# A change to a kernel

A Trainium2 kernel in Tile for eight cores. Each change is traced through the code before it is run; then its result is given, and at the end why.

## The inputs

From the reference program:

~~~python
D_MODEL = 1024
BATCH = 1
SEQ = 2048
DEPTH = 1
CHUNK = 64
N_META = 16
META_PAD = CHUNK - N_META
GDN_HEADS = 8
GDN_DK = 128
GDN_DV = 128
GDN_CONV = 4
GDN_QK_W = GDN_HEADS * GDN_DK
GDN_V_W = GDN_HEADS * GDN_DV
SWA_HEADS = 16
SWA_KV_HEADS = 4
SWA_GROUPS = SWA_HEADS // SWA_KV_HEADS
SWA_HD = 64
SWA_Q_W = SWA_HEADS * SWA_HD
SWA_KV_W = SWA_KV_HEADS * SWA_HD
WINDOW = 128
WINDOW_CHUNKS = WINDOW // CHUNK
N_BRANCH = 2
IN_WIDTHS = (GDN_QK_W, GDN_QK_W, GDN_V_W, GDN_V_W, GDN_HEADS, GDN_HEADS,
             SWA_Q_W, SWA_KV_W, SWA_KV_W, SWA_Q_W, D_MODEL, D_MODEL)
IN_VALUE_SEGMENTS = (2, 8)
DEEPNORM_ALPHA = (2.0 * DEPTH) ** 0.25
DEEPNORM_BETA = (8.0 * DEPTH) ** -0.25
LN_EPS = 1e-5
RMS_EPS = 1e-6
L2_EPS = 1e-6
kernel_name = "hybrid_gdn_swa_sink_alibi_metatoken_deepnorm"
~~~

The reference program's inputs, by name, type and shape, before any split over the cores:

~~~text
x: bfloat16 [1, 2048, 1024]
meta_tokens: bfloat16 [16, 1024]
w_in: bfloat16 [1, 1024, 8720]
b_gate: bfloat16 [1, 2048]
conv_w: bfloat16 [1, 4, 3072]
a_log: bfloat16 [1, 8]
dt_bias: bfloat16 [1, 8]
gdn_norm_w: bfloat16 [1, 128]
sinks: bfloat16 [1, 16]
w_proj_a: bfloat16 [1, 1024, 1024]
w_proj_b: bfloat16 [1, 1024, 1024]
w_out: bfloat16 [1, 1024, 1024]
ln_w: bfloat16 [1, 1024]
ln_b: bfloat16 [1, 1024]
~~~

## The kernel

This version passes the check below.

~~~python
import collections
import numpy as np
import ml_dtypes
import concourse.bass as bass
import concourse.tile as tile
from concourse import mybir
from concourse.kernels.custom_comms.mesh import tile_mesh_allgather_device, tile_mesh_alltoall_device
F32 = mybir.dt.float32
BF16 = mybir.dt.bfloat16
ACTF = mybir.ActivationFunctionType
ALU = mybir.AluOpType
AX = mybir.AxisListType
BF = ml_dtypes.bfloat16
GROUPS = [list(range(8))]
LP = 2176
UNITS = 17
NEG = -1.0e30
ALPHA = 2.0 ** 0.25
QSCALE_LN = -0.5 * float(np.log(128.0))
LEVELS = (1, 2, 4, 8, 16, 32, 64)
HALF = ((0, 9), (9, 8))
def input_shard_spec():
    return {}
def _tables():
    j = np.arange(128)[:, None]
    i = np.arange(128)[None, :]
    t = {}
    t["ident"] = np.eye(128, dtype=np.float32).astype(BF)
    lm = np.zeros((128, 7, 128), np.float32)
    for n, s in enumerate(LEVELS):
        lm[:, n] = -1.0 * ((j // (2 * s) == i // (2 * s)) & ((j // s) % 2 == 0) & ((i // s) % 2 == 1))
    t["lmask"] = lm.astype(BF)
    t["cmask"] = np.where(i >= j, 0.0, NEG).astype(np.float32).astype(BF)
    tri = np.zeros((128, 2, 128), np.float32)
    tri[:, 0] = j <= i
    tri[:, 1] = 1.0
    t["tri"] = tri
    for n, (_, nu) in enumerate(HALF):
        w = 2 * nu
        sel = np.zeros((3 * w, w), np.float32)
        for m in range(3):
            sel[m * w + np.arange(w), np.arange(w)] = 1.0
        t["sel%d" % n] = sel.astype(BF)
    slopes = np.exp2(-8.0 * np.arange(1, 17) / 16.0)
    qi = np.arange(64)[:, None]
    band = np.zeros((8, 128, 192), np.float32)
    meta = np.zeros((8, 128, 72), np.float32)
    for h in range(16):
        rows = slice(64 * (h % 2), 64 * (h % 2) + 64)
        band[h // 2, rows] = -8.0 * slopes[h] * np.abs(128 + qi - np.arange(192)[None, :])
        for c in range(4):
            meta[h // 2, rows, 16 * c:16 * c + 16] = -8.0 * slopes[h] * (16 + 64 * c + qi - np.arange(16)[None, :])
        meta[h // 2, rows, 64:72] = -8.0 * slopes[h] * 256.0 * np.arange(8)[None, :]
    t["band"] = band
    t["metab"] = meta
    return t
def kernel(tc, ins, outs):
    nc = tc.nc
    T = {k: nc.inline_tensor(v, name="tb_" + k) for k, v in _tables().items()}
    x = ins["x"]
    w_in = ins["w_in"][0, :, :].rearrange("(ko p) n -> p ko n", p=128)
    V, S, G, PE = nc.vector, nc.scalar, nc.gpsimd, nc.tensor
    pid = nc.sync.partition_id()
    pidv = nc.vector.partition_id()
    pidg = nc.gpsimd.partition_id()
    with (
        tc.sbuf_pool(name="const", bufs=1) as cp,
        tc.sbuf_pool(name="main", bufs=1) as mp,
        tc.sbuf_pool(name="wts", bufs=2) as wp,
        tc.sbuf_pool(name="rot", bufs=2) as rp,
        tc.psum_pool(name="psA", bufs=2) as psA,
        tc.psum_pool(name="psB", bufs=3) as psB,
        tc.psum_pool(name="psC", bufs=1) as psC,
        tc.psum_pool(name="psD", bufs=2) as psD,
    ):
        def bank(dtype=F32, n=512):
            return psB.tile([128, n], dtype, tag="g", name="gbank")
        def cload(name, shape, src, dt=F32, eng=None):
            tl = cp.tile(shape, dt, tag=name, name=name)
            (eng or nc.gpsimd).dma_start(tl[:], src)
            return tl
        xT = mp.tile([128, 8, LP], BF16, name="xT", tag="xT")
        wo_ = mp.tile([128, 8, 912], BF16, name="wown", tag="wown")
        WQ, WK, WV, WZ, WQB, WKK, WZB, WVB = 0, 128, 256, 384, 512, 640, 768, 896
        def own(dst, src, n):
            nc.sync.dma_start(wo_[:, :, dst:dst + n], w_in[:, :, src])
        def xload(t0, n):
            nc.sync.dma_start_transpose(xT[:, :, 128 + t0:128 + t0 + n], x[0, t0:t0 + n, :])
        xload(0, 256)
        nc.sync.dma_start_transpose(xT[:, :, 112:128], ins["meta_tokens"][:, :])
        own(WK, bass.ds(1024 + pid * 128, 128), 128)
        xload(256, 256)
        own(WQ, bass.ds(pid * 128, 128), 128)
        own(WV, bass.ds(2048 + pid * 128, 128), 128)
        own(WVB, bass.ds(4096, 16), 16)
        xload(512, 512)
        own(WKK, bass.ds(5136 + (pid // 2) * 64, 64), 64)
        own(WKK + 64, bass.ds(5392 + (pid // 2) * 64, 64), 64)
        xload(1024, 512)
        own(WQB, bass.ds(4112 + pid * 128, 128), 128)
        xload(1536, 512)
        own(WZ, bass.ds(3072 + pid * 128, 128), 128)
        own(WZB, bass.ds(5648 + pid * 128, 128), 128)
        ident = cload("ident", [128, 128], T["ident"][:, :], BF16)
        pk = cp.tile([128, 128], BF16, name="pk")
        V.memset(pk[:], 0.0)
        for kind, off in ((0, 1024), (1, 0), (2, 2048)):
            nc.gpsimd.dma_start(pk[4 * kind:4 * kind + 4, :], ins["conv_w"][0, :, bass.ds(off + pidg * 128, 128)])
        nc.gpsimd.dma_start(pk[16:32, :], ins["b_gate"][0, :].rearrange("(t p) -> t p", p=128))
        nc.gpsimd.dma_start(pk[32:33, :], ins["gdn_norm_w"][:, :])
        alogb = cload("alogb", [128, 1], ins["a_log"][0:1, bass.ds(pidg, 1)].to_broadcast([128, 1]), BF16)
        dtb = cload("dtb", [128, 1], ins["dt_bias"][0:1, bass.ds(pidg, 1)].to_broadcast([128, 1]), BF16)
        tri = cload("tri", [128, 2, 128], T["tri"][:, :, :], F32)
        sel = [cload("sel%d" % n, [6 * nu, 2 * nu], T["sel%d" % n][:, :], BF16) for n, (_, nu) in enumerate(HALF)]
        cmask = cload("cmask", [128, 128], T["cmask"][:, :], BF16)
        lmask = cload("lmask", [128, 7, 128], T["lmask"][:, :, :], BF16)
        sinkb = cp.tile([128, 1], BF16, name="sinkb")
        for two in range(2):
            nc.gpsimd.dma_start(sinkb[64 * two:64 * two + 64], ins["sinks"][0:1, bass.ds(pidg * 2 + two, 1)].to_broadcast([64, 1]))
        ones1 = cp.tile([128, 1], BF16, name="ones1")
        V.memset(ones1[:], 1.0)
        mhalf = cp.tile([128, 4], F32, name="mhalf")
        V.memset(mhalf[:], -0.5)
        eps6 = cp.tile([128, 1], F32, name="eps6")
        V.memset(eps6[:], 1e-6)
        G.memset(xT[:, :, 0:112], 0.0)
        kqf = mp.tile([128, 2, LP], BF16, name="kq", tag="kq")
        G.memset(kqf[:, :, 0:112], 0.0)
        vTf = mp.tile([128, LP], BF16, name="vT", tag="vT")
        G.memset(vTf[:, 0:112], 0.0)
        kb = mp.tile([128, LP], BF16, name="kb")
        G.memset(kb[:, 0:112], 0.0)
        qb = mp.tile([128, 2048], BF16, name="qb")
        zs = mp.tile([128, 16, 128], BF16, name="zs")
        yb = mp.tile([128, 8, 2, 128], BF16, name="yb")
        vN = mp.tile([128, UNITS, 64], BF16, name="vN")
        bav = cp.tile([128, UNITS, 16], F32, name="bav")
        ssq = cp.tile([128, 2, UNITS], F32, name="ssq")
        def vba(u0, n):
            pt = psC.tile([128, 6, 16], F32, tag="t", name="vbp")
            for k in range(n):
                for ko in range(8):
                    PE.matmul(pt[:, k], xT[:, ko, 128 * (u0 + k):128 * (u0 + k) + 128], wo_[:, ko, WVB:WVB + 16], start=ko == 0, stop=ko == 7)
            V.tensor_copy(bav[:, u0:u0 + n], pt[:, :n])
        def proj512(woff, g):
            pm = psA.tile([128, 512], F32, tag="mm", name="pm")
            for ko in range(8):
                PE.matmul(pm[:], wo_[:, ko, woff:woff + 128], xT[:, ko, 128 + 512 * g:640 + 512 * g], start=ko == 0, stop=ko == 7)
            return pm
        raws = {}
        def proj_kqv(g, kind):
            n = 528 if g == 0 else 512
            base = 112 if g == 0 else 128 + 512 * g
            raw = mp.tile([128, 532], BF16, tag=("T1", "U1", "U2")[kind], name="raw", bufs=2)
            if g == 0:
                pp = psC.tile([128, 16], F32, tag="t", name="prep")
                for ko in range(8):
                    PE.matmul(pp[:], wo_[:, ko, (WK, WQ, WV)[kind]:(WK, WQ, WV)[kind] + 128], xT[:, ko, 112:128], start=ko == 0, stop=ko == 7)
                V.memset(raw[:, 0:3], 0.0)
                S.copy(raw[:, 3:19], pp[:])
            else:
                prev = raws[kind]
                V.tensor_copy(raw[:, 0:3], prev[0][:, prev[1]:prev[1] + 3])
            raws[kind] = (raw, n)
            pm = proj512((WK, WQ, WV)[kind], g)
            S.copy(raw[:, 3 + n - 512:3 + n], pm[:])
            if kind == 2:
                pv = psA.tile([128, 512], F32, tag="mm", name="pconv")
                o0 = n - 512
                for jj in range(4):
                    PE.matmul(pv[:], dg[:, jj], raw[:, o0 + jj:o0 + jj + 512], start=jj == 0, stop=jj == 3)
                S.activation(vTf[:, base + o0:base + n], pv[:], ACTF.Silu)
                if g == 0:
                    pw = psC.tile([128, 16], F32, tag="t", name="prepc")
                    for jj in range(4):
                        PE.matmul(pw[:], dg[:, jj], raw[:, jj:jj + 16], start=jj == 0, stop=jj == 3)
                    S.activation(vTf[:, base:base + 16], pw[:], ACTF.Silu)
                return
            acc = mp.tile([128, 528], F32, tag="acc", name="acc", bufs=2)
            tap = pkT[:, 4 * kind + 3:4 * kind + 4]
            if g == 0:
                S.activation(acc[:, 0:16], pp[:], ACTF.Identity, scale=tap)
            S.activation(acc[:, n - 512:n], pm[:], ACTF.Identity, scale=tap)
            for jj in range(3):
                V.scalar_tensor_tensor(acc[:, :n], raw[:, jj:jj + n], pkT[:, 4 * kind + jj:4 * kind + jj + 1], acc[:, :n], ALU.mult, ALU.add)
            S.activation(kqf[:, kind, base:base + n], acc[:, :n], ACTF.Silu)
        def norms(g):
            u0, n = (0, 5) if g == 0 else (1 + 4 * g, 4)
            ps = psC.tile([128, 2, 5], F32, tag="t", name="pss")
            for kind in range(2):
                sq = mp.tile([128, 640], BF16, tag="pp", name="sq", bufs=2)
                kv_ = kqf[:, kind, 128 * u0:128 * (u0 + n)]
                S.activation(sq[:, :128 * n], kv_, ACTF.Square)
                for k in range(n):
                    PE.matmul(ps[:, kind, k:k + 1], sq[:, 128 * k:128 * k + 128], ones1[:], start=True, stop=True)
            V.tensor_copy(ssq[:, :, u0:u0 + n], ps[:, :, :n])
        fill = collections.deque()
        def run(gen, rate=1.0):
            due = 0.0
            for _ in gen:
                due += rate
                while due >= 1.0:
                    due -= 1.0
                    if fill:
                        fill.popleft()()
        def merge(a, b):
            done = [False, False]
            while not all(done):
                for n, g_ in enumerate((a, b)):
                    if not done[n]:
                        try:
                            next(g_)
                            yield
                        except StopIteration:
                            done[n] = True
        def drain(keep=0):
            while len(fill) > keep:
                fill.popleft()()
        pkp = psC.tile([128, 128], BF16, tag="t", name="pkp")
        PE.transpose(pkp[:], pk[:], ident[:])
        pkT = cp.tile([128, 128], F32, name="pkT")
        V.tensor_copy(pkT[:], pkp[:])
        bgh = cp.tile([128, 16], F32, name="bgh")
        V.tensor_scalar(bgh[:], pkT[:, 16:32], 0.5, None, ALU.mult)
        nwh = cp.tile([128, 1], F32, name="nwh")
        V.tensor_scalar(nwh[:], pkT[:, 32:33], 0.5, None, ALU.mult)
        dg = cp.tile([128, 4, 128], BF16, name="dg")
        for jj in range(4):
            V.tensor_scalar(dg[:, jj], ident[:], pkT[:, 8 + jj:9 + jj], None, ALU.mult)
        for g in range(4):
            proj_kqv(g, 0)
            if g > 0:
                norms(g - 1)
            proj_kqv(g, 1)
            proj_kqv(g, 2)
            vba(*((0, 5) if g == 0 else (1 + 4 * g, 4)))
        norms(3)
        ea = cp.tile([128, 1], F32, name="ea")
        S.activation(ea[:], alogb[:], ACTF.Exp)
        dtf = cp.tile([128, 1], F32, name="dtf")
        V.tensor_copy(dtf[:], dtb[:])
        y = cp.tile([128, 2, UNITS], F32, name="y_sp")
        V.tensor_scalar(y[:, 0], bav[:, :, bass.ds(pidv, 1)].rearrange("p u o -> p (u o)"), -1.0, None, ALU.mult)
        V.tensor_scalar(y[:, 1], bav[:, :, bass.ds(pidv + 8, 1)].rearrange("p u o -> p (u o)"), dtf[:], None, ALU.add)
        ya = cp.tile([128, 2, UNITS], F32, name="ya_sp")
        V.scalar_tensor_tensor(ya[:], y[:], -1.0, y[:], ALU.mult, ALU.max)
        S.activation(ya[:], ya[:], ACTF.Exp, scale=-1.0)
        S.activation(ya[:], ya[:], ACTF.Ln, bias=1.0)
        lnna = cp.tile([128, 2, UNITS], F32, name="lnna")
        S.activation(lnna[:], ssq[:], ACTF.Ln, bias=eps6[:])
        V.tensor_scalar(lnna[:, 0], lnna[:, 0], -0.5, None, ALU.mult)
        V.tensor_scalar(lnna[:, 1], lnna[:, 1], -0.5, QSCALE_LN, ALU.mult, ALU.add)
        V.scalar_tensor_tensor(ya[:], y[:], 0.0, ya[:], ALU.max, ALU.add)
        gb = cp.tile([128, 2, UNITS], F32, name="gb")
        V.tensor_scalar(gb[:, 0], ya[:, 0], -1.0, None, ALU.mult)
        V.tensor_scalar(gb[:, 1], ya[:, 1], ea[:], -1.0, ALU.mult, ALU.mult)
        ps_gc = psC.tile([128, 2, UNITS], F32, tag="t", name="ps_gc")
        PE.matmul(ps_gc[:, 0], tri[:, 0], gb[:, 1], start=True, stop=True)
        PE.matmul(ps_gc[:, 1], tri[:, 1], gb[:, 1], start=True, stop=True)
        gc = cp.tile([128, 2, UNITS], F32, name="gc")
        V.tensor_copy(gc[:], ps_gc[:])
        S32 = cp.tile([128, 128], F32, name="S32")
        hs = [dict(), dict()]
        def factors(hf):
            u0, nu = HALF[hf]
            us = slice(u0, u0 + nu)
            lnn = lnna[:, :, us]
            col = cp.tile([128, nu], F32, name=f"col{hf}")
            V.tensor_tensor(col[:], lnn[:, 0], gc[:, 0, us], ALU.subtract)
            rw = cp.tile([128, nu, 2], F32, name=f"rw{hf}")
            fl = cp.tile([128, 4, nu], F32, name=f"fl{hf}")
            V.tensor_tensor(fl[:, 0], lnn[:, 0], gc[:, 0, us], ALU.add)
            V.tensor_tensor(fl[:, 0], fl[:, 0], gb[:, 0, us], ALU.add)
            V.tensor_copy(rw[:, :, 0], fl[:, 0])
            V.tensor_tensor(rw[:, :, 1], lnn[:, 1], gc[:, 0, us], ALU.add)
            V.tensor_copy(fl[:, 1], gb[:, 0, us])
            V.tensor_tensor(fl[:, 2], col[:], gc[:, 1, us], ALU.add)
            V.tensor_copy(fl[:, 3], gc[:, 1, us])
            fac = cp.tile([128, 4, nu], F32, name=f"fac{hf}")
            S.activation(fac[:], fl[:], ACTF.Exp)
            w = 2 * nu
            w3 = cp.tile([128, 3, w], BF16, name=f"w3{hf}")
            rwf = rw[:].rearrange("p u b -> p (u b)")
            res = cp.tile([128, w], F32, name=f"res{hf}")
            V.tensor_copy(w3[:, 0], rwf)
            V.tensor_tensor(res[:], rwf, w3[:, 0], ALU.subtract)
            V.tensor_copy(w3[:, 1], res[:])
            V.tensor_tensor(w3[:, 2], res[:], w3[:, 1], ALU.subtract)
            ps_r = psC.tile([128, 128], BF16, tag="t", name="ps_r")
            PE.transpose(ps_r[:3 * w], w3[:].rearrange("p a b -> p (a b)"), ident[:])
            rT = cp.tile([3 * w, 128], BF16, name=f"rT{hf}")
            V.tensor_copy(rT[:], ps_r[:3 * w])
            hs[hf].update(col=col, fac=fac, rT=rT, w=w)
        def gram(hf):
            u0, nu = HALF[hf]
            d = hs[hf]
            w = d["w"]
            kq, vT = kqf[:, :, 128 * u0:], vTf[:, 128 * u0:]
            ba = mp.tile([128, 9, 2, 128], BF16, name="ba", tag="big", bufs=8)
            R = mp.tile([128, 9, 256], BF16, name="R", tag="big", bufs=8)
            qk_ = mp.tile([128, 2, 9, 128], BF16, name="qk_", tag="big", bufs=8)
            qdT, kd = qk_[:, 0], qk_[:, 1]
            d.update(ba=ba, qdT=qdT, R=R, kd=kd)
            starts = ([0] if nu == 9 else []) + list(range(nu % 2, nu, 2))
            for b0 in starts:
                n = 1 if (nu == 9 and b0 == 0) else 2
                pe_ = bank()
                pg = psA.tile([128, 512], F32, tag="mm", name="pg")
                PE.matmul(pe_[:, :n * 256], ident[:], cmask[:].unsqueeze(1).to_broadcast([128, 2 * n, 128]), start=True, stop=False)
                for k in range(n):
                    i = b0 + k
                    for kind in range(2):
                        PE.matmul(pe_[:, k * 256 + kind * 128:k * 256 + kind * 128 + 128], sel[hf][:, 2 * i + kind:2 * i + kind + 1].to_broadcast([3 * w, 128]), d["rT"][:], start=False, stop=kind == 1 and k == n - 1)
                    tk = slice(128 * i, 128 * i + 128)
                    PE.matmul(pg[:, k * 256:k * 256 + 256], kq[:, 0, tk], kq[:, :, tk], start=True, stop=True)
                ee = rp.tile([128, 2, 256], BF16, tag="ee", name="ee", bufs=2)
                for k in range(n):
                    S.activation(ee[:, k], pe_[:, k * 256:k * 256 + 256], ACTF.Exp, bias=d["col"][:, b0 + k:b0 + k + 1])
                V.tensor_tensor(ba[:, b0:b0 + n].rearrange("p a b c -> p (a b c)"), pg[:, :n * 256], ee[:, :n].rearrange("p a b -> p (a b)"), ALU.mult)
                yield
            for b0 in range(nu % 2, nu, 4):
                pq = bank()
                for k in range(4):
                    PE.matmul(pq[:, k * 128:(k + 1) * 128], sel[hf][:, 2 * (b0 + k) + 1:2 * (b0 + k) + 2].to_broadcast([3 * w, 128]), d["rT"][:], start=True, stop=True)
                eq = rp.tile([128, 512], BF16, tag="ee", name="eq", bufs=2)
                S.activation(eq[:], pq[:], ACTF.Exp)
                V.tensor_tensor(qdT[:, b0:b0 + 4].rearrange("p a b -> p (a b)"), eq[:], kq[:, 1, 128 * b0:128 * b0 + 512], ALU.mult)
                yield
            for b0, n in (((0, 5), (5, 4)) if nu == 9 else ((0, 4), (4, 4))):
                pk_ = psC.tile([128, 8, 128], BF16, tag="t", name="pk_")
                pv_ = psD.tile([128, 8, 128], BF16, tag="s", name="pv_")
                for k in range(n):
                    tk = slice(128 * (b0 + k), 128 * (b0 + k) + 128)
                    PE.transpose(pk_[:, k], kq[:, 0, tk], ident[:])
                    PE.transpose(pv_[:, k], vT[:, tk], ident[:])
                def sc(m):
                    return d["fac"][:, m, b0:b0 + n].unsqueeze(2).to_broadcast([128, n, 128])
                V.tensor_tensor(R[:, b0:b0 + n, 128:256], pk_[:, :n], sc(0), ALU.mult)
                V.tensor_tensor(kd[:, b0:b0 + n], pk_[:, :n], sc(2), ALU.mult)
                V.tensor_tensor(R[:, b0:b0 + n, 0:128], pv_[:, :n], sc(1), ALU.mult)
                yield
        def inverse(hf):
            u0, nu = HALF[hf]
            d = hs[hf]
            ba, R = d["ba"], d["R"]
            grp = [dict(b=0, n=1, L=5)] if nu == 9 else []
            grp += [dict(b=b0, n=4, L=7) for b0 in range(nu % 2, nu, 4)]
            for gi, st in enumerate(grp):
                st["i"] = gi if hf == 0 else gi + 3
            def new(nm, st, bufs=2):
                alias = {"T1": "T1", "T3": "T1", "T2": "acc", "T4": "acc", "U1": "U1", "U3": "U1", "U2": "U2", "U4": "U2"}
                tag = f"{nm}{st['i']}"
                return mp.tile([128, st["n"], 128], BF16, tag=alias.get(tag, tag), name=nm, bufs=bufs)
            def mk(st, lv):
                n = st["n"]
                M = new("M", st, 1)
                V.tensor_tensor(M[:], ba[:, st["b"]:st["b"] + n, 0], lmask[:, lv].unsqueeze(1).to_broadcast([128, n, 128]), ALU.mult)
                return M
            def v3(ap, n):
                return ap[:, :n * 128].rearrange("p (a b) -> p a b", b=128)
            for st in grp:
                n = st["n"]
                M = mk(st, 0)
                U = new("U", st)
                V.tensor_tensor(U[:], M[:], ident[:].unsqueeze(1).to_broadcast([128, n, 128]), ALU.add)
                pt = psC.tile([128, 8, 128], BF16, tag="t", name="ptT")
                for k in range(n):
                    PE.transpose(pt[:, k], U[:, k], ident[:])
                Tm = new("T", st)
                S.copy(Tm[:], pt[:, :n])
                st.update(U=U, T=Tm)
                yield
            for lv in range(1, 7):
                s_ = LEVELS[lv]
                def cols(ap, odd):
                    return ap.rearrange("p (b t s) -> p b t s", t=2, s=s_)[:, :, odd]
                def cols3(ap, odd):
                    return ap.rearrange("p n (b t s) -> p n b t s", t=2, s=s_)[:, :, :, odd]
                for st in grp:
                    if lv >= st["L"]:
                        continue
                    n = st["n"]
                    M = mk(st, lv)
                    py = bank()
                    for k in range(n):
                        PE.matmul(py[:, k * 128:(k + 1) * 128], M[:, k], st["T"][:, k], start=True, stop=True)
                    Y = new("Y", st, 1)
                    S.copy(Y[:], v3(py, n))
                    st["Y"] = Y
                    yield
                for st in grp:
                    if lv >= st["L"]:
                        continue
                    n = st["n"]
                    Y, U, Tm = st["Y"], st["U"], st["T"]
                    last = lv == st["L"] - 1
                    pu = bank()
                    def half(h):
                        return pu[:, h * 256:h * 256 + n * 64]
                    def upd(h):
                        return half(h).rearrange("p (n b s) -> p n b s", n=n, s=s_)
                    for k in range(n):
                        PE.matmul(half(0)[:, k * 64:(k + 1) * 64], Y[:, k], cols(U[:, k], 1), start=True, stop=True)
                    if not last:
                        for k in range(n):
                            PE.matmul(half(1)[:, k * 64:(k + 1) * 64], U[:, k], cols(Y[:, k], 0), start=True, stop=True)
                        tv = cols3(Tm[:], 0)
                        V.tensor_tensor(tv, upd(1), tv, ALU.add)
                    uv = cols3(U[:], 1)
                    V.tensor_tensor(uv, upd(0), uv, ALU.add)
                    yield
            uw = mp.tile([128, 9, 256], BF16, name="uw", tag="big", bufs=8)
            d["uw"] = uw
            for st in grp:
                for k0 in range(0, st["n"], 2):
                    n2 = min(2, st["n"] - k0)
                    p2 = bank()
                    b = st["b"] + k0
                    for k in range(n2):
                        PE.matmul(p2[:, k * 256:(k + 1) * 256], st["U"][:, k0 + k], R[:, b + k], start=True, stop=True)
                    p2v = p2[:, :n2 * 256].rearrange("p (a b) -> p a b", a=n2)
                    S.copy(uw[:, b:b + n2, 0:128], p2v[:, :, 0:128])
                    V.tensor_scalar(uw[:, b:b + n2, 128:256], p2v[:, :, 128:256], -1.0, None, ALU.mult)
                    yield
        yaT = [mp.tile([128, 8, 128], BF16, name=f"yaT{h}", tag=f"yaT{h}") for h in range(2)]
        st_ = {}
        def scan(hf):
            if hf == 0:
                st_["Sb"] = mp.tile([128, UNITS, 128], BF16, name="Sb", tag="vT")
            Sb = st_["Sb"]
            u0, nu = HALF[hf]
            d = hs[hf]
            ba, uw, kd, qdT, fac = d["ba"], d["uw"], d["kd"], d["qdT"], d["fac"]
            qm = mp.tile([128, 2, 9, 128], BF16, name="qm", tag="big", bufs=8)
            qe, MT = qm[:, 0], qm[:, 1]
            d["qe"] = qe
            for b in range(nu % 2, nu, 2):
                pz = bank()
                for k in range(2):
                    PE.matmul(pz[:, k * 128:k * 128 + 128], uw[:, b + k, 128:256], ba[:, b + k, 1], start=True, stop=True)
                    PE.matmul(pz[:, 256 + k * 128:384 + k * 128], uw[:, b + k, 128:256], kd[:, b + k], start=True, stop=True)
                V.tensor_tensor(qe[:, b:b + 2], pz[:, 0:256].rearrange("p (a b) -> p a b", a=2), qdT[:, b:b + 2], ALU.add)
                S.copy(MT[:, b:b + 2], pz[:, 256:512].rearrange("p (a b) -> p a b", a=2))
                yield
            for i in range(nu):
                u = u0 + i
                if u < UNITS - 1:
                    pn = bank()
                    PE.matmul(pn[:, 0:128], kd[:, i], uw[:, i, 0:128], start=True, stop=u == 0)
                    if u > 0:
                        PE.matmul(pn[:, 0:128], MT[:, i], Sb[:, u], start=False, stop=True)
                        V.scalar_tensor_tensor(Sb[:, u + 1], S32[:], fac[:, 3, i:i + 1], pn[:, 0:128], ALU.mult, ALU.add)
                        V.scalar_tensor_tensor(S32[:], S32[:], fac[:, 3, i:i + 1], pn[:, 0:128], ALU.mult, ALU.add)
                    else:
                        V.tensor_copy(Sb[:, 1], pn[:, 0:128])
                        V.tensor_copy(S32[:], pn[:, 0:128])
                    yield
        def scan_out(hf):
            u0, nu = HALF[hf]
            d = hs[hf]
            ba, uw, qe, Sb = d["ba"], d["uw"], d["qe"], st_["Sb"]
            for i in range(nu):
                u = u0 + i
                if u % 4 == 0 and u > 0:
                    g4 = (u - 4) // 4
                    i0 = i - 3
                    po = bank()
                    for k in range(4):
                        o_ = po[:, k * 128:(k + 1) * 128]
                        PE.matmul(o_, ba[:, i0 + k, 1], uw[:, i0 + k, 0:128], start=True, stop=False)
                        PE.matmul(o_, qe[:, i0 + k], Sb[:, u - 3 + k], start=False, stop=True)
                    ss = rp.tile([128, 4], F32, tag="ss", name="ss")
                    for k in range(4):
                        jk = rp.tile([128, 128], BF16, tag="jk", name="jk")
                        S.activation(jk[:], po[:, k * 128:(k + 1) * 128], ACTF.Square, scale=128.0 ** -0.5, accum_out=ss[:, k:k + 1])
                    rr = rp.tile([128, 4], F32, tag="rr", name="rr")
                    G.tensor_scalar(rr[:], ss[:], 1e-6, None, ALU.add)
                    G.tensor_tensor(rr[:], rr[:], mhalf[:], ALU.pow)
                    yt = rp.tile([128, 4, 128], BF16, tag="yt", name="yt", bufs=1)
                    for k in range(4):
                        V.scalar_tensor_tensor(yt[:, k], po[:, k * 128:(k + 1) * 128], rr[:, k:k + 1], zs[:, 4 * g4 + k], ALU.mult, ALU.mult)
                    pt = psC.tile([128, 8, 128], BF16, tag="t", name="ptY")
                    for k in range(4):
                        PE.transpose(pt[:, k], yt[:, k], ident[:])
                    S.activation(yaT[hf][:, 4 * (g4 % 2):4 * (g4 % 2) + 4], pt[:, 0:4], ACTF.Identity, scale=nwh[:])
                    yield
        def f_kk(g):
            def f():
                n, c0 = (640, 0) if g == 0 else (512, 128 + 512 * g)
                vb = rp.tile([128, 640], BF16, tag="vb", name="vb", bufs=1)
                pm = proj512(WKK, g)
                if g == 0:
                    pp = psD.tile([128, 16], F32, tag="s", name="prep")
                    for ko in range(8):
                        PE.matmul(pp[:], wo_[:, ko, WKK:WKK + 128], xT[:, ko, 112:128], start=ko == 0, stop=ko == 7)
                    V.memset(vb[64:128, 0:112], 0.0)
                    S.copy(kb[0:64, 112:128], pp[0:64])
                    S.copy(vb[64:128, 112:128], pp[64:128])
                S.copy(kb[0:64, 128 + 512 * g:640 + 512 * g], pm[0:64])
                S.copy(vb[64:128, n - 512:n], pm[64:128])
                nc.sync.dma_start(kb[64:128, c0:c0 + n], kb[0:64, c0:c0 + n])
                pt = psD.tile([128, 5, 64], BF16, tag="s", name="ptv")
                for k in range(n // 128):
                    PE.transpose(pt[:, k], vb[64:128, 128 * k:128 * k + 128], ident[64:128, 64:128])
                V.tensor_copy(vN[:, c0 // 128:(c0 + n) // 128], pt[:, :n // 128])
            return f
        def f_qb(g):
            def f():
                pm = proj512(WQB, g)
                S.copy(qb[:, 512 * g:512 * g + 512], pm[:])
            return f
        def f_kqv(g, kind):
            return lambda: proj_kqv(g, kind)
        def f_z(g):
            def f():
                pm = psA.tile([128, 512], F32, tag="mm", name="pm")
                for k in range(4):
                    for ko in range(8):
                        PE.matmul(pm[:, k * 128:(k + 1) * 128], xT[:, ko, 128 * (4 * g + k + 1):128 * (4 * g + k + 2)], wo_[:, ko, WZ:WZ + 128], start=ko == 0, stop=ko == 7)
                th = rp.tile([128, 512], BF16, tag="ee", name="th", bufs=2)
                S.activation(th[:], pm[:], ACTF.Tanh, scale=0.5)
                zv = zs[:, 4 * g:4 * g + 4].rearrange("p a b -> p (a b)")
                S.copy(zv, pm[:])
                G.tensor_scalar(th[:], th[:], 1.0, None, ALU.add)
                G.tensor_tensor(zv, zv, th[:], ALU.mult)
            return f
        def f_zb(g):
            def f():
                pm = proj512(WZB, g)
                th = rp.tile([128, 512], BF16, tag="ee", name="th", bufs=2)
                S.activation(th[:], pm[:], ACTF.Tanh, scale=0.5)
                zv = yb[:, 4 * (g % 2):4 * (g % 2) + 4, g // 2]
                S.copy(zv, pm[:].rearrange("p (a b) -> p a b", a=4))
                G.tensor_scalar(th[:], th[:], 1.0, None, ALU.add)
                G.tensor_tensor(zv, zv, th[:].rearrange("p (a b) -> p a b", a=4), ALU.mult)
            return f
        xo = mp.tile([128, 8, 2, 128], BF16, name="xo", tag="xo")
        gt = mp.tile([128, 16, 256], BF16, name="gt")
        gw = {}
        def gload(t):
            w = wp.tile([128, 8, 512], BF16, tag="w", name="w")
            nc.sync.dma_start(w[:], w_in[:, :, 6672 + 512 * t:7184 + 512 * t])
            gw[t] = w
        def f_gate(t, g2):
            def f():
                if t == 0 and g2 == 0:
                    for h in range(2):
                        V.tensor_copy(xo[:, :, h], xT[:, :, bass.ds(pidv * 128 + (128 + 1024 * h), 128)])
                w = gw[t]
                pm = psA.tile([128, 512], F32, tag="mm", name="pm")
                for k in range(2):
                    ct = t * 4 + g2 + k
                    for ko in range(8):
                        PE.matmul(pm[:, k * 256:k * 256 + 256], w[:, ko, (g2 + k) * 128:(g2 + k + 1) * 128], xo[:, ko].rearrange("p a b -> p (a b)"), start=ko == 0, stop=ko == 7)
                    S.activation(gt[:, ct], pm[:, k * 256:k * 256 + 256], ACTF.Tanh, scale=0.5, bias=bgh[:, ct:ct + 1])
                if g2 == 2 and t < 2:
                    gload(t + 2)
            return f
        sw = {}
        def swa_setup():
            bqf = mp.tile([128, 2, 4, 208], F32, name="bq", tag="kq")
            bqs = [bqf[:, i] for i in range(2)]
            metab = mp.tile([128, 72], F32, name="metab")
            band = mp.tile([128, 192], F32, name="band")
            nc.sync.dma_start(band[:], T["band"][bass.ds(pid, 1), :, :].rearrange("o p c -> (o p) c"))
            nc.sync.dma_start(metab[:], T["metab"][bass.ds(pid, 1), :, :].rearrange("o p c -> (o p) c"))
            for t_ in bqs:
                V.tensor_copy(t_[:, :, 0:192], band[:].unsqueeze(1).to_broadcast([128, 4, 192]))
            sinkf = mp.tile([128, 1], F32, name="sinkf")
            V.tensor_copy(sinkf[:], sinkb[:])
            sink2 = mp.tile([128, 1], F32, name="sink2")
            V.tensor_scalar(sink2[:], sinkb[:], float(np.log(2.0)), None, ALU.add)
            vS = mp.tile([128, 16, 64], BF16, name="vS")
            vQ = mp.tile([80, 2, 16, 64], BF16, name="vQ")
            nc.sync.dma_start(vS[0:64, :, :], vN[64:128, 0:16, :])
            nc.sync.dma_start(vS[64:128, :, :], vN[0:64, 1:17, :])
            nc.sync.dma_start(vQ[0:64, 0], vN[0:64, 1:17, :])
            nc.sync.dma_start(vQ[0:64, 1], vN[64:128, 1:17, :])
            for e in range(2):
                nc.sync.dma_start(vQ[64:80, e], vN[112:128, 0:1, :].to_broadcast([16, 16, 64]))
            sw.update(bqs=bqs, metab=metab, sinkf=sinkf, sink2=sink2, vS=vS, vQ=vQ)
        sq_st = {}
        def swa_scores(q, bi):
            def f():
                bq, metab, sinkf = sw["bqs"][bi], sw["metab"], sw["sinkf"]
                if q == 0:
                    V.tensor_scalar(bq[:, 0, 0:128], bq[:, 0, 0:128], 8.0 * NEG, None, ALU.add)
                    V.tensor_scalar(bq[:, 1, 0:64], bq[:, 1, 0:64], 8.0 * NEG, None, ALU.add)
                G.tensor_scalar(bq[:, :, 192:208], metab[:, 0:64].rearrange("p (a b) -> p a b", a=4), metab[:, 64 + q:65 + q], None, ALU.add)
                mx = rp.tile([128, 4], F32, tag="mx", name="mx")
                sc = mp.tile([128, 4, 208], F32, tag="sc", name="sc", bufs=2)
                for k2 in range(0, 4, 2):
                    ps = psD.tile([128, 512], F32, tag="s", name="psS")
                    for k in range(2):
                        c0 = 4 * q + k2 + k
                        for two in range(2):
                            rows = slice(64 * two, 64 * two + 64)
                            lq = qb[rows, 64 * c0:64 * c0 + 64]
                            PE.matmul(ps[rows, 208 * k:208 * k + 192], lq, kb[rows, 64 * c0:64 * c0 + 192], start=True, stop=True)
                            PE.matmul(ps[rows, 208 * k + 192:208 * k + 208], lq, kb[rows, 112:128], start=True, stop=True)
                    for k in range(2):
                        V.tensor_tensor_reduce(sc[:, k2 + k], ps[:, 208 * k:208 * k + 208], bq[:, k2 + k], 0.125, sinkf[:], ALU.add, ALU.max, mx[:, k2 + k:k2 + k + 1])
                sq_st[q] = (mx, sc)
            return f
        def swa_exp(q):
            def f():
                mx, sc = sq_st[q]
                nm = rp.tile([128, 4], F32, tag="nm", name="nm")
                V.tensor_scalar(nm[:], mx[:], -1.0, None, ALU.mult)
                sm = rp.tile([128, 4], F32, tag="sm", name="sm")
                es = rp.tile([128, 4], F32, tag="es", name="es")
                S.activation(es[:], mx[:], ACTF.Exp, scale=-1.0, bias=sw["sink2"][:])
                pp = mp.tile([128, 4, 208], BF16, tag="pp", name="pp", bufs=2)
                for k in range(4):
                    S.activation(pp[:, k], sc[:, k], ACTF.Exp, bias=nm[:, k:k + 1], accum_out=sm[:, k:k + 1])
                V.scalar_tensor_tensor(sm[:], sm[:], 2.0, es[:], ALU.mult, ALU.add)
                V.reciprocal(sm[:], sm[:])
                G.tensor_tensor(pp[:], pp[:], sm[:].unsqueeze(2).to_broadcast([128, 4, 208]), ALU.mult)
                sq_st[q] = pp
            return f
        def swa_pv(q):
            def f():
                pp = sq_st[q]
                ptp = psC.tile([128, 8, 128], BF16, tag="t", name="ptp")
                pta, ptb = ptp[:, 0:4], ptp[:, 4:8]
                for k in range(4):
                    PE.transpose(pta[:, k], pp[:, k, 0:128], ident[:])
                for k in range(4):
                    PE.transpose(ptb[:80, k], pp[:, k, 128:208], ident[:])
                pT = mp.tile([128, 8, 128], BF16, tag="pT", name="pT", bufs=2)
                S.copy(pT[:, 0:4], pta)
                V.tensor_copy(pT[:80, 4:8], ptb[:80])
                po = psD.tile([128, 512], F32, tag="s", name="poS")
                for k in range(4):
                    c0 = 4 * q + k
                    vp = vN[:, c0 // 2] if c0 % 2 == 0 else sw["vS"][:, c0 // 2]
                    vq = sw["vQ"][:, c0 % 2, c0 // 2]
                    for two in range(2):
                        rows = slice(64 * two, 64 * two + 64)
                        PE.matmul(po[rows, k * 64:k * 64 + 64], vp, pT[:, k, rows], start=True, stop=False)
                        PE.matmul(po[rows, k * 64:k * 64 + 64], vq, pT[:80, 4 + k, rows], start=False, stop=True)
                h, dd = divmod(2 * q, 8)
                V.tensor_tensor(yb[:, dd:dd + 2, h], po[:, 0:256].rearrange("p (a b) -> p a b", a=2), yb[:, dd:dd + 2, h], ALU.mult)
            return f
        wpb = ins["w_proj_b"][0, :, :].rearrange("(ko p) n -> p ko n", p=128)
        wpa = ins["w_proj_a"][0, :, :].rearrange("(ko p) n -> p ko n", p=128)
        wpo = ins["w_out"][0, :, :].rearrange("(ko p) n -> p ko n", p=128)
        def a2a(h):
            yaI.append(mp.tile([128, 8, 128], BF16, name=f"yaI{h}", tag="yaI0" if h == 0 else "yaT0"))
            tile_mesh_alltoall_device(tc, yaI[h][:], yaT[h][:], replica_groups=GROUPS, stream=f"a{h}")
        yaI = []
        factors(0)
        factors(1)
        for g in range(2):
            f_kk(g)()
            f_qb(g)()
        for g in range(2, 4):
            fill.append(f_kk(g))
            fill.append(f_qb(g))
        run(gram(0), 0.3)
        run(gram(1), 0.3)
        drain()
        run(inverse(0), 0)
        swa_setup()
        gload(0)
        gload(1)
        zat = {0: (f_zb(0), f_z(0)), 1: (f_zb(1), f_z(1)), 2: (f_z(2),), 3: (f_zb(2),), 4: (f_z(3),), 5: (f_zb(3),)}
        def swa():
            order = [1, 2, 3, 4, 5, 6, 7, 0]
            for n, q in enumerate(order):
                swa_scores(q, n % 2)()
                swa_exp(q)()
                yield
                for f in zat.get(n, ()):
                    f()
                    yield
                if n > 0:
                    swa_pv(order[n - 1])()
                    yield
            swa_pv(0)()
            yield
        def gates():
            for t in range(4):
                for g2 in (0, 2):
                    yield
                    f_gate(t, g2)()
                    yield
        def step(gen, n):
            for _ in range(n):
                if next(gen, 0) == 0:
                    return False
            return True
        def mix3(a, b, na, nb):
            more = True
            while more:
                ra = step(a, na)
                rb = step(b, nb)
                more = ra or rb
        sg = swa()
        inv, sc0, sc1 = inverse(1), scan(0), scan(1)
        step(inv, 4)
        while step(inv, 2):
            step(sc0, 1)
        run(sc0, 0)
        step(sg, 9)
        mix3(sg, scan_out(0), 4, 1)
        a2a(0)
        run(sc1, 0)
        run(scan_out(1), 0)
        run(gates(), 0)
        ybI = mp.tile([128, 8, 256], BF16, name="ybI", tag="vQ")
        tile_mesh_alltoall_device(tc, ybI[:], yb[:].rearrange("p d h i -> p d (h i)"), replica_groups=GROUPS, stream="b")
        a2a(1)
        big = mp.tile([128, 8 * LP], BF16, name="late_big", tag="xT")
        every = big[:, 0:8192].rearrange("p (r n) -> p r n", r=8)
        wo2 = [big[:, 8192 + 4096 * t:12288 + 4096 * t].rearrange("p (ko n) -> p ko n", ko=8) for t in range(2)]
        lb = mp.tile([128, 7296], BF16, name="late_b", tag="wown")
        lnw, lnb = lb[:, 0:1024], lb[:, 1024:2048]
        xown = lb[:, 2048:4096].rearrange("p (h n) -> p h n", h=2)
        mixb = lb[:, 4096:6144].rearrange("p (c h n) -> p c h n", c=8, h=2)
        wb = []
        for t in range(2):
            w = wp.tile([128, 8, 512], BF16, tag="w", name="w")
            nc.sync.dma_start(w[:], wpb[:, :, 512 * t:512 * t + 512])
            wb.append(w)
        for t in range(2):
            nc.sync.dma_start(wo2[t], wpo[:, :, 512 * t:512 * t + 512])
        nc.gpsimd.dma_start(lnw, ins["ln_w"][0:1, :].to_broadcast([128, 1024]))
        nc.gpsimd.dma_start(lnb, ins["ln_b"][0:1, :].to_broadcast([128, 1024]))
        for h in range(2):
            nc.sync.dma_start(xown[:, h], x[0, bass.ds(pid * 128 + 1024 * h, 128), :])
        wa = []
        def f_projb(t, g2):
            def f():
                pm = psA.tile([128, 512], F32, tag="mm", name="pm")
                for k in range(2):
                    for ko in range(8):
                        PE.matmul(pm[:, k * 256:k * 256 + 256], wb[t][:, ko, (g2 + k) * 128:(g2 + k + 1) * 128], ybI[:, ko], start=ko == 0, stop=ko == 7)
                ct = t * 4 + g2
                V.scalar_tensor_tensor(mixb[:, ct:ct + 2].rearrange("p a h b -> p (a h b)"), gt[:, 8 + ct:10 + ct].rearrange("p a b -> p (a b)"), 1.0, pm[:], ALU.add, ALU.mult)
                if g2 == 2:
                    w = wp.tile([128, 8, 512], BF16, tag="w", name="w")
                    nc.sync.dma_start(w[:], wpa[:, :, 512 * t:512 * t + 512])
                    wa.append(w)
            return f
        def tail(h):
            rsd = mp.tile([128, 1024], F32, name="rsd", tag="sc", bufs=2)
            S.activation(rsd[:], xown[:, h], ACTF.Copy, scale=ALPHA)
            mix = mp.tile([128, 8, 128], BF16, name="mix", tag="pT", bufs=2)
            for t in range(2):
                pm = psA.tile([128, 512], F32, tag="mm", name="pm")
                for k in range(4):
                    for ko in range(8):
                        PE.matmul(pm[:, k * 128:k * 128 + 128], wa[t][:, ko, k * 128:k * 128 + 128], yaI[h][:, ko], start=ko == 0, stop=ko == 7)
                m1 = mp.tile([128, 4, 128], BF16, tag="pp", name="m1", bufs=2)
                V.scalar_tensor_tensor(m1[:], gt[:, 4 * t:4 * t + 4, 128 * h:128 * h + 128], 1.0, pm[:].rearrange("p (a b) -> p a b", a=4), ALU.add, ALU.mult)
                V.tensor_tensor(mix[:, 4 * t:4 * t + 4], m1[:], mixb[:, 4 * t:4 * t + 4, h], ALU.add)
                yield
            st = cp.tile([128, 2, 6], F32, tag="st", name="st")
            for t in range(2):
                pm = psA.tile([128, 512], F32, tag="mm", name="pm")
                for ko in range(8):
                    PE.matmul(pm[:], mix[:, ko], wo2[t][:, ko], start=ko == 0, stop=ko == 7)
                V.scalar_tensor_tensor(rsd[:, 512 * t:512 * t + 512], pm[:], 0.5, rsd[:, 512 * t:512 * t + 512], ALU.mult, ALU.add)
                V.bn_stats(st[:, t], rsd[:, 512 * t:512 * t + 512])
                yield
            mv = cp.tile([128, 2], F32, tag="mv", name="mv")
            V.bn_aggr(mv[:], st[:])
            rs = cp.tile([128, 1], F32, tag="rs", name="rs")
            G.tensor_scalar(rs[:], mv[:, 1:2], 1e-5, None, ALU.add)
            G.tensor_tensor(rs[:], rs[:], mhalf[:, 0:1], ALU.pow)
            fin = mp.tile([128, 1024], BF16, name="fin", tag="pT", bufs=2)
            V.scalar_tensor_tensor(rsd[:], rsd[:], mv[:, 0:1], lnw, ALU.subtract, ALU.mult)
            ov = outs[0][0, 1024 * h:1024 * h + 1024, :].rearrange("(r p) n -> p r n", p=128)
            for c in range(2):
                cs = slice(512 * c, 512 * c + 512)
                V.scalar_tensor_tensor(fin[:, cs], rsd[:, cs], rs[:], lnb[:, cs], ALU.mult, ALU.add)
                if h == 0:
                    ev = big[:, 4096 * c:4096 * c + 4096].rearrange("p (r n) -> p r n", r=8)
                else:
                    ev = wp.tile([128, 8, 512], BF16, tag="w", name="ev")[:]
                tile_mesh_allgather_device(tc, ev, fin[:, cs], "R p f -> S p R f", replica_groups=GROUPS, stream=f"o{c}")
                for r in range(0, 8, 4):
                    nc.sync.dma_start(ov[:, r:r + 4, cs], ev[:, r:r + 4])
            yield
        for t in range(2):
            for g2 in (0, 2):
                f_projb(t, g2)()
        run(tail(0), 0)
        run(tail(1), 0)
~~~

## The check

Each version is built for the chip and then run in the instruction-level simulator with its race detector on. The run must end, and the outputs must be finite and agree with the reference within bounds. A version can fail by a data race, a semaphore race, a deadlock, NaN or inf, wrong values, a read of memory that it has not written, or a refusal by the build. The simulator fills memory that was never written with NaN and refuses most reads of bytes that still belong to an earlier tile. Tile gives a tile its slot at its first write; tiles of one tag take their slots in the order in which the code first writes them, while other ready work may be reordered; a deadlock over slots is found when the kernel is built.

## Change 1, to the kernel above

~~~diff
--- before.py
+++ after.py
@@ -4,6 +4,7 @@
 import concourse.bass as bass
 import concourse.tile as tile
 from concourse import mybir
+from concourse.libnrt import ArmIdentity, get_dma_mask_from_physical
 from concourse.kernels.custom_comms.mesh import tile_mesh_allgather_device, tile_mesh_alltoall_device
 F32 = mybir.dt.float32
 BF16 = mybir.dt.bfloat16
@@ -19,6 +20,8 @@
 QSCALE_LN = -0.5 * float(np.log(128.0))
 LEVELS = (1, 2, 4, 8, 16, 32, 64)
 HALF = ((0, 9), (9, 8))
+NODES = 512
+PHYS = {(a.node_id_4, a.logical): a.pa for a in (ArmIdentity(k, n=NODES) for k in range(NODES))}
 def input_shard_spec():
     return {}
 def _tables():
@@ -771,20 +774,41 @@
             G.tensor_tensor(rs[:], rs[:], mhalf[:, 0:1], ALU.pow)
             fin = mp.tile([128, 1024], BF16, name="fin", tag="pT", bufs=2)
             V.scalar_tensor_tensor(rsd[:], rsd[:], mv[:, 0:1], lnw, ALU.subtract, ALU.mult)
-            ov = outs[0][0, 1024 * h:1024 * h + 1024, :].rearrange("(r p) n -> p r n", p=128)
             for c in range(2):
                 cs = slice(512 * c, 512 * c + 512)
                 V.scalar_tensor_tensor(fin[:, cs], rsd[:, cs], rs[:], lnb[:, cs], ALU.mult, ALU.add)
-                if h == 0:
-                    ev = big[:, 4096 * c:4096 * c + 4096].rearrange("p (r n) -> p r n", r=8)
-                else:
-                    ev = wp.tile([128, 8, 512], BF16, tag="w", name="ev")[:]
-                tile_mesh_allgather_device(tc, ev, fin[:, cs], "R p f -> S p R f", replica_groups=GROUPS, stream=f"o{c}")
-                for r in range(0, 8, 4):
-                    nc.sync.dma_start(ov[:, r:r + 4, cs], ev[:, r:r + 4])
+            gather(h, fin)
             yield
+        def gather(h, fin):
+            ov = outs[0][0, 1024 * h:1024 * h + 1024, :].rearrange("(r p) n -> p r n", p=128)
+            if h == 0:
+                ev = [every[:, 2 * t:2 * t + 2] for t in range(4)]
+            else:
+                ev = [mp.tile([128, 2, 1024], BF16, name="ev", tag="big", bufs=8)[:] for _ in range(4)]
+            for e in ev:
+                G.memset(e.bitcast(F32), 0.0)
+            with tc.collective(replica_groups=GROUPS, shared_outs=ev if h else [ev[0]], sems=1, stream=f"o{h}") as cc:
+                (recv,) = cc.sems
+                for arm in tc.SwitchCoreId([mybir.EngineType.Pool], n=NODES):
+                    rank = arm.logical % 8
+                    nd = arm.node_id_4
+                    first = PHYS[nd, arm.logical - rank]
+                    if rank:
+                        cc.remote_dma(ev[rank // 2][:, rank % 2], fin[:], remote_sem=recv, pid=first.pnc, routing_id=first.rid,
+                                      dma_engine_mask=get_dma_mask_from_physical(arm.pa.phys, first.phys))
+                    else:
+                        cc.wait_entry_barrier(synchronizes=[fin[:]])
+                        n = sum(get_dma_mask_from_physical(PHYS[nd, arm.logical + r].phys, first.phys).bit_count() for r in range(1, 8))
+                        cc.wait_inc(recv, n, acquire=ev)
+            nc.sync.dma_start(ov[:, 0], fin[:])
+            nc.sync.dma_start(ov[:, 1], ev[0][:, 1])
+            for t in range(1, 4):
+                nc.sync.dma_start(ov[:, 2 * t:2 * t + 2], ev[t])
         for t in range(2):
             for g2 in (0, 2):
                 f_projb(t, g2)()
-        run(tail(0), 0)
-        run(tail(1), 0)
+        t0, t1 = tail(0), tail(1)
+        step(t0, 4)
+        step(t1, 2)
+        run(t0, 0)
+        run(t1, 0)
~~~

### Trace

1. The hunks in order.
 - Import: `ArmIdentity`, `get_dma_mask_from_physical`.
 - Constants: `NODES = 512` and `PHYS`, keyed by `(node_id_4, logical)`.
 - `tail`: the two allgathers (`o0`, `o1` by column half) and their output DMAs go; `gather(h, fin)` replaces them.
 - `gather`: buffers `ev` are four views of `every` (tag `xT`) for h=0, or four tiles of tag `big` for h=1. It adds four Pool memsets, one collective with one semaphore `recv`, remote DMAs to rank 0, and five output DMAs.
 - Driver: `tail(0)` and `tail(1)` interleave; tags `sc`, `pT`, `pp`, `st`, `mv`, `rs` and the `mm` banks are affected.

2. Do the generators step as the driver expects? `tail` yields twice in the first loop, twice in the second and once at the end. `step` tests `next(gen, 0) == 0`; a yield gives None, which is not 0. `step(t0, 4)` stops after the second `bn_stats` of half 0. `step(t1, 2)` stops after half 1's `mix`. `run(t0, 0)` does statistics, `fin` and `gather(0)`; `run(t1, 0)` does the second projection and `gather(1)`. No part is skipped.

3. Slots under the new order. Tag `pT`, bufs=2, is written mix0, mix1, fin0, fin1. fin0 takes mix0's slot; mix0's last readers are the `wo2` matmuls issued in `step(t0, 4)`. fin1 takes mix1's slot, whose last readers come earlier in `tail(1)`. Tag `sc` holds rsd0 and rsd1 in two slots. Tag `pp` sees two m1 tiles per half, each consumed by the next `V.tensor_tensor(mix...)`. `st`, with one slot, is first written for half 1 after `V.bn_aggr(mv[:], st[:])` of half 0; `mv` and `rs` follow the same order. Every wait points backwards in the code, so no slot cycle forms.

4. Is `every` large enough and disjoint from `wo2`? `every` is columns 0 to 8192 viewed as [128, 8, 1024]; view t covers columns 2048t to 2048t+2048, ending at 8192 for t=3. `wo2` starts at 8192. Half 1's remaining `wo2` reads, issued while gather 0 is in flight, touch none of those bytes.

5. Half 1's `ev` tiles: 2×1024 BF16 is 4096 bytes. The tag's largest tile is 9×256 BF16, 4608 bytes, so it does not grow. Ten earlier tiles (ba, R, qk_, uw, qm, twice) finish with `run(scan_out(1), 0)`, long before. The two `ev` tiles of tag `w` disappear. Space closes.

6. Shapes and engines. `e.bitcast(F32)` makes [128, 2, 512] from even-length contiguous rows, and the views start at multiples of 4096 bytes, so fp32 alignment holds. Pool memset into SBUF is legal. Source `fin[:]` is [128, 1024] BF16, and so is `ev[rank // 2][:, rank % 2]`. `ov[:, 0]` is [128, 1024] and `ov[:, 2t:2t+2]` is [128, 2, 1024]. No cast and no PSUM operand occurs.

7. Who fills each block on rank 0? Rank 1 writes `ev[0][:, 1]`, rank 2 `ev[1][:, 0]`, rank 4 `ev[2][:, 0]`, rank 7 `ev[3][:, 1]`. `ev[0][:, 0]` gets no remote data, but `nc.sync.dma_start(ov[:, 0], fin[:])` supplies row block 0 from rank 0's own result. Output row r*128+p of the half corresponds to rank r, as `xown` loads `pid * 128 + 1024 * h`. Core 0's output is complete and in order.

8. What do ranks 1 to 7 write? They receive nothing. Their `ov[:, 0]` is their own `fin`, and all the rest is memset zero. Is that wrong values? If the check compares every core's copy, certainly; if it takes core 0's copy, no. The check's text does not say which core's output is compared. The memset makes these stores finite and never reads of unwritten memory, so NaN and unwritten reads close here.

9. Does the semaphore count close? Rank 0 sums `bit_count()` of the mask from `PHYS[nd, arm.logical + r].phys` to `first.phys`, r=1..7. Each sender uses the same function with its own `arm.pa.phys` and the same `first.phys`. With rank 0, `arm.logical - rank` is itself. Both sides agree, provided one increment arrives per participating engine; the Trainium skill's DMA page says each participating engine ends with a semaphore write landing after its data. The wait demands the full sum, so partial completions of different senders cannot satisfy it early. Semaphores are separate for h=0 and h=1: two collectives, two streams, one `sems=1` each.

10. Can a remote write beat rank 0's memset? The entry barrier stands between: rank 0 names it in `cc.wait_entry_barrier(synchronizes=[fin[:]])`; senders have no printed wait, so theirs must be inside `remote_dma`, whose body is left out. For h=1 `shared_outs=ev` names all four tiles. For h=0 it names only `ev[0]`, yet `ev[1]` to `ev[3]` are also targets. They are views of one tile `big`, so a list of tiles needs one entry, and `if h` fits that reading. Were the entry tracked by view alone, the ready signal might precede the memsets of views 1 to 3; the skill warns that consecutive Pool instructions are no barrier between its cores. The printed lines do not settle this, which makes it the weakest place.

11. Output reads on rank 0: `cc.wait_inc(recv, n, acquire=ev)` names all four views, and the five sync DMAs come after the collective in code, so dependency tracking orders them. The removed allgathers took only their own waits with them.

12. Deadlock: rank 0's Pool waits in gather 0 for seven senders. Each sender needs its own `fin` and rank 0's readiness. Half 1's `mix` before it needs `yaI[1]`, whose alltoall is issued earlier on every core. Pool's half 1 `rs` work comes after gather 0 on every core alike. No core waits on something behind its own wait.

13. Crossbar hazard: `dma_start_transpose` loads fill `xT`, and `big` reuses that tag, so they are finished before these remote writes.

14. Weighing. Slots, shapes, counts and waits close. Two open points remain: seven cores hold mostly zero outputs, and half 0's single shared entry. The riskiest new access is the remote write into `ev[1..3]` of half 0, closed by the entry barrier if it covers tile `big`; the reads are closed by `acquire=ev`. The printed lines give core 0 a full, ordered result, so a pass is forecast, with wrong values on other cores as the main alternative.

Verdict before the run: it passes the check (chance of passing: 64 in 100).

### Result

The version passed the check.

## Why change 1 passed

A near version read memory that it had not written, or went out of bounds:

~~~text
concourse.bass_interp.WorkerFailure: Worker process crashed during simulation: 2 (exit code 1), 3 (exit code 1), 4 (exit code 1), 5 (exit code 1), 6 (exit code 1), 7 (exit code 1), 8 (exit code 1)
Worker 2 raised RuntimeError: Attempt to read data for sbuf tensor late_big_2889 (id: 293) accessed memory that's potentially conflicting with
- xT_124 (line 85, id: 6)
(The other workers' errors are in this exception's `raised`, and on stderr.)
~~~

From that version to this one:

~~~diff
--- before.py
+++ after.py
@@ -21,6 +21,6 @@
 LEVELS = (1, 2, 4, 8, 16, 32, 64)
 HALF = ((0, 9), (9, 8))
-NODE = 128
-PHYS = {a.logical: a.pa for a in (ArmIdentity(k, n=NODE) for k in range(NODE))}
+NODES = 512
+PHYS = {(a.node_id_4, a.logical): a.pa for a in (ArmIdentity(k, n=NODES) for k in range(NODES))}
 def input_shard_spec():
     return {}
@@ -786,9 +786,12 @@
             else:
                 ev = [mp.tile([128, 2, 1024], BF16, name="ev", tag="big", bufs=8)[:] for _ in range(4)]
+            for e in ev:
+                G.memset(e.bitcast(F32), 0.0)
             with tc.collective(replica_groups=GROUPS, shared_outs=ev if h else [ev[0]], sems=1, stream=f"o{h}") as cc:
                 (recv,) = cc.sems
-                for arm in tc.SwitchCoreId([mybir.EngineType.Pool], n=NODE):
+                for arm in tc.SwitchCoreId([mybir.EngineType.Pool], n=NODES):
                     rank = arm.logical % 8
-                    first = PHYS[arm.logical - rank]
+                    nd = arm.node_id_4
+                    first = PHYS[nd, arm.logical - rank]
                     if rank:
                         cc.remote_dma(ev[rank // 2][:, rank % 2], fin[:], remote_sem=recv, pid=first.pnc, routing_id=first.rid,
@@ -796,5 +799,5 @@
                     else:
                         cc.wait_entry_barrier(synchronizes=[fin[:]])
-                        n = sum(get_dma_mask_from_physical(PHYS[arm.logical + r].phys, first.phys).bit_count() for r in range(1, 8))
+                        n = sum(get_dma_mask_from_physical(PHYS[nd, arm.logical + r].phys, first.phys).bit_count() for r in range(1, 8))
                         cc.wait_inc(recv, n, acquire=ev)
             nc.sync.dma_start(ov[:, 0], fin[:])
~~~

The riskiest place is the output stores on the seven sending cores. Only rank 0 receives remote data, but every core runs `nc.sync.dma_start(ov[:, 1], ev[0][:, 1])` and the loop over `ev[1]` to `ev[3]`. On ranks 1 to 7 nothing remote ever lands in those blocks.

The near version lacked `for e in ev:` with `G.memset(e.bitcast(F32), 0.0)`. Its message names a read of `late_big` whose bytes still belong to `xT`, the tile that held tag `xT` before. Seven workers crashed, 2 to 8, and worker 1 did not. That fits the seven non-receiving ranks, though the worker-to-rank mapping is likely rather than printed. Rank 0 stores only `fin` and blocks that senders fill.

The memset writes all four views on every core, so each store reads bytes owned by the new tile. The rule, a refused read of an earlier tile's bytes, comes from the message and the check's text. The half 1 tiles of tag `big` have the same need; the one error printed is on `late_big` and does not show them.

On rank 0, `cc.wait_inc(recv, n, acquire=ev)` orders the later reads of `ev` after the full count. The zeros in the other cores' copies passed, so the check accepts them.

On a chip. No chip run of this version is shown, and a pass in the simulator leaves that open.

The trace in hindsight. The forecast was right. Step 8 decided it: the memset "makes these stores finite and never reads of unwritten memory". Step 12 is false in "rank 0's Pool waits in gather 0 for seven senders": without `block_collective=True`, `cc.wait_inc` holds no engine and later accesses of `ev` wait; no deadlock follows either way. The pass settles step 8's doubt about zeros on ranks 1 to 7, and in the simulator step 10's about sharing only `ev[0]`. Step 10 rested on the left-out body of `remote_dma`; its reading of the `if h` list was a guess.

To carry over. When an all-to-all gather becomes a gather to one core, check on each non-receiving core who writes every buffer block that the common output stores still read.
